# A change to a kernel

A Trainium2 kernel in Tile. Each change is traced through the code before it is run; then its result is given, and at the end why.

## The inputs

From the reference program:

~~~python
D_MODEL = 1024
BATCH = 1
SEQ = 512
DEPTH = 2
N_EVEN = (DEPTH + 1) // 2
N_ODD = DEPTH // 2
EPS = 1e-6
NEG_INF = -1e30
Q_BLOCK = 128
FOX_WIDTH = D_MODEL // 2
FOX_HEAD_DIM = 64
FOX_HEADS = FOX_WIDTH // FOX_HEAD_DIM
SC_WIDTH = D_MODEL - FOX_WIDTH
SC_GROUPS = SC_WIDTH // 64
SC_K = 3
AB_IN = 3 * FOX_WIDTH + FOX_HEADS + 3 * SC_WIDTH
LRU_WIDTH = D_MODEL
LRU_BW = 256
LRU_BLOCKS = LRU_WIDTH // LRU_BW
RG_CONV_K = 4
RG_C = 8.0
RG_MIN_RAD = 0.9
RG_MAX_RAD = 0.999
MEM_LEN = 256
MEM_HEADS = 4
MEM_HEAD_DIM = D_MODEL // MEM_HEADS
D_FF = ((8 * D_MODEL // 3 + 255) // 256) * 256
D_MIX = D_MODEL
POOL_WIDTH = D_MIX // 4
POOL_WINDOWS = (2, 4, 8, 16)
POOL_GROUP_DIM = POOL_WIDTH // len(POOL_WINDOWS)
NSA_WIDTH = D_MIX - POOL_WIDTH
N_Q_HEADS = 8
HEAD_DIM = NSA_WIDTH // N_Q_HEADS
N_KV_GROUPS = 2
HEADS_PER_GROUP = N_Q_HEADS // N_KV_GROUPS
KV_WIDTH = N_KV_GROUPS * HEAD_DIM
N_BRANCHES = 3
CMP_STRIDE = 16
CMP_BLOCK = 2 * CMP_STRIDE
SLC_BLOCK = 64
WINDOW = 512
def setup_inputs(seed=0):
    out = dict(first_inputs(seed))
    for name, value in second_inputs(seed + 1).items():
        if name != "x":
            out[name + "_2"] = value
    return out
def setup_inputs(seed=0):
    import zlib
    import numpy as np
    out = dict(_drawn_inputs(seed))
    spreads = {}
    factors = {'g_mix_post': 2.668,
     'g_cross_pre': 3.039,
     'g_cross_post': 2.722,
     'g_ffn_pre': 2.776,
     'g_ffn_post': 3.911,
     'c_conv_b': 3.164,
     'c_b_a': 39.359,
     'c_b_i': 8.0,
     'pool_scale_2': 22.623,
     'cmp_pos_k_2': 90.331,
     'cmp_k_w1_2': 2.841,
     'cmp_k_w2_2': 2.874,
     'cmp_pos_v_2': 33.072,
     'ln1_b_2': 3.445,
     'b_gate_2': 2.855}
    for name, (base, spread) in spreads.items():
        noise = np.random.default_rng([zlib.crc32(name.encode()), seed]).standard_normal(out[name].shape)
        drawn = base * np.exp(spread * noise) if base else spread * noise
        out[name] = jnp.asarray(drawn.astype(out[name].dtype))
    for name, factor in factors.items():
        out[name] = (out[name] * factor).astype(out[name].dtype)
    return out
~~~

## The kernel

This version passes the check below. Parts that the changes do not touch are left out, as marked.

~~~python
from contextlib import ExitStack
import numpy as np
import concourse.bass as bass
import concourse.tile as tile
from concourse import mybir
from concourse._compat import with_exitstack
F32 = mybir.dt.float32
F32R = mybir.dt.float32r
AF = mybir.ActivationFunctionType
OP = mybir.AluOpType
AX = mybir.AxisListType
P = 128
T = 512
NT = T // P
D = 1024
ND = D // P
DEPTH = 2
MEM = 256
NEG = -1e30
RMS_EPS = 1e-6
LN_EPS = 1e-5
ALPHA = (2.0 * DEPTH) ** 0.25
DFF = 2816
PARTS = ((0, 8), (8, 7), (15, 7))
FOXW = 512
HD2 = 96
GELU_C = 0.044715
GELU_S = 0.7978845608028654
UNIT = 512
AHEAD = 4
LOADS = 2
WBUFS = AHEAD + 4
HALF = T // 2
HALVES = ((0, HALF), (HALF, T))
TAIL = 4
J = dict(pre=(0, 0, 2, 4), post=(0, 1, 0, 5), lead=2, behind=(1, 2, 4), boost=1)
GROUPED = 2
PACK = ((0, 0, 96, 0, 0), (1, 64, 32, 0, 96), (1, 0, 64, 1, 0), (2, 0, 64, 1, 64), (2, 64, 32, 2, 96), (3, 0, 96, 2, 0))
ROWS = [((k * P, P, 0),) for k in range(ND)]
# ... lines 40 to 60 left out
        ent.append(((n,), ND, lambda i, n=n: _cols(i[n][0])))
# ... lines 62 to 83 left out
    at, o = {}, 0
    for key, n, _ in ent:
        at[key] = (o, n)
# ... lines 87 to 107 left out
        self.stage, self.parts, self.high, self.held = {}, {}, [], set()
        self.behind = lambda: None
        self.on = nc.vector
# ... lines 111 to 119 left out
                s = pool.tile([P, UNIT], F32, tag="ws", bufs=LOADS + 1, name=f"ws{i}")
# ... lines 121 to 127 left out
            h = pool.tile([P, UNIT], F32R, tag="wh", bufs=WBUFS, name=f"wh{i}")
            l = pool.tile([P, UNIT], F32R, tag="wl", bufs=WBUFS, name=f"wl{i}")
# ... lines 130 to 144 left out
    def take(self, key, hold=False, ahead=AHEAD):
        i = self.used
        if hold:
            self.held.add(i)
        if self.record:
            self.order.append(key)
            self._ahead(i + 1, i + 1)
        else:
            assert self.order[i] == key, (i, key, self.order[i])
            self._low(i + ahead - 1)
            self._ahead(i + 1 + ahead + LOADS, i + 1 + ahead)
        self._low(i)
        self.used += 1
        self.behind()
        h, l = self.parts.pop(i)
        return (h, l, i) if hold else (h, l)
    def release(self, units):
        self.held -= {u[2] for u in units}
def _run_all(gen):
    try:
        while True:
            next(gen)
    except StopIteration as e:
        return e.value
def _weave(main, fill, rate):
    due = 0.0
    for _ in main:
        due += rate
        while due >= 1.0:
            due -= 1.0
            next(fill, None)
    for _ in fill:
        pass
class _Stages:
    def __init__(self):
        self.live = []
    def tick(self):
        self.live = [g for g in self.live if next(g, self) is not self]
    def add(self, gen):
        if next(gen, self) is not self:
            self.live.append(gen)
# ... lines 186 to 190 left out
        self.c, self.rhs, self.rows, self.parts, self.n = core, rhs, rows, parts, len(keysets)
        self.keys = list(zip(*keysets))
        self.at = [(i, j) for i, keys in enumerate(self.keys) for j in range(_width(keys[0]) // P)]
# ... lines 194 to 201 left out
        (t0, t1), r = self.parts[part], self.rows[k]
        b = [x[:, t0:t1] for x in self.rhs(k)]
        w = slice(P * j, P * j + P)
        for ps, u in zip(self.pss, self.units[i]):
# ... lines 206 to 208 left out
class _Products:
    def __init__(self, core, keys, rhs, rows, grouped):
        self.c, self.keys, self.rhs, self.rows, self.grouped = core, keys, rhs, rows, grouped
# ... lines 212 to 217 left out
    def early(self, chunks, there):
        c, behind = self.c, [None, None]
        for k in chunks + [None, None]:
# ... lines 221 to 231 left out
            behind = [k, last]
# ... lines 233 to 239 left out
    def tail(self):
        c, tiles, K = self.c, {}, len(self.rows)
        for half, (t0, t1) in enumerate(HALVES):
            for m in range(ND - TAIL, ND):
# ... lines 244 to 246 left out
                at = [(u, slice(P * j, P * j + P)) for u, key in zip(units, self.keys(m)) for j in range(_width(key) // P)]
# ... lines 248 to 254 left out
class _Squares:
    def __init__(self, core):
        self.c, self.parts = core, None
    def add(self, m, src, t0, t1):
        c, act = self.c, self.c.nc.scalar.activation
        if self.parts is None:
            self.parts = [c.t("acc", 2), c.t("sq", 2)]
        if m in (0, ND - 1):
            act(self.parts[m > 0][:, t0:t1], src, AF.Square)
            return
        acc, sq = self.parts[0][:, t0:t1], c.t()[:, t0:t1]
        act(sq, src, AF.Square)
        c.nc.gpsimd.tensor_tensor(acc, acc, sq, op=OP.add)
class _Rms:
    def __init__(self, core, gp, g, summed=False):
        self.c, self.gp, self.g, self.summed = core, gp, g, summed
        self.y2, self.x2, self.r, self.R = _Squares(core), _Squares(core), {}, {}
    def tile(self, m, ps, t0, t1):
        c, nc = self.c, self.c.nc
        y, src = c.y[:, m, t0:t1], ps[:, t0:t1]
        if self.summed:
            nc.vector.scalar_tensor_tensor(y, src, 0.5, y, op0=OP.mult, op1=OP.add)
            self.y2.add(m, y, t0, t1)
        else:
# ... lines 279 to 291 stand in the diff
        for half, (t0, t1) in enumerate(HALVES):
            for k in range(ND):
                x, t, hh = c.x[:, k, t0:t1], c.t()[:, t0:t1], c.hh[:, k, t0:t1]
                nc.vector.scalar_tensor_tensor(t, c.y[:, k, t0:t1], self.gp[:, k:k + 1], self.R[half],
# ... lines 296 to 304 left out
    def _low(self, k, t0, t1):
        c, nc, g = self.c, self.c.nc, self.g
        x, hh, hl = c.x[:, k, t0:t1], c.hh[:, k, t0:t1], c.hl[:, k, t0:t1]
# ... lines 308 to 310 left out
        else:
            nc.vector.scalar_tensor_tensor(hl, x, g[:, k:k + 1], hh.bitcast(F32), op0=OP.mult, op1=OP.subtract)
            self.x2.add(k, x, t0, t1)
# ... lines 314 to 320 stand in the diff
        if self.scale is None:
            nc.vector.tensor_tensor(x, src, x, op=OP.add)
        else:
            nc.vector.scalar_tensor_tensor(x, src, self.scale, x, op0=OP.mult, op1=OP.add)
        if m == 0:
            return
        if m == 1:
            mean = c.ps("Y")
            nc.tensor.matmul(mean, c.avg, c.x[:, 0], start=True, stop=True)
            shift = c.keep(mean)
            for k in range(ND):
                on = nc.vector if k < 2 else nc.gpsimd
                on.tensor_tensor(c.x[:, k], c.x[:, k], shift, op=OP.subtract)
            self.d = [c.t("acc", 2), c.x[:, ND - 1]]
            nc.vector.tensor_tensor(self.d[0], c.x[:, 0], x, op=OP.add)
            self.x2.add(0, c.x[:, 0], 0, T)
        elif m < ND - 1:
            d = self.d[0][:, t0:t1]
            nc.gpsimd.tensor_tensor(d, d, x, op=OP.add)
# ... lines 340 to 371 stand in the diff
                else:
                    nc.scalar.activation(c.hh[:, k, t0:t1], t, AF.Identity, scale=g, bias=b)
                    if rest:
                        self._low(*rest)
                    rest = k, f, t0, t1
# ... lines 377 to 384 left out
class _Core:
    def __init__(self, ctx, tc, w, pv, ramp, xT, memT, out, order, record):
# ... lines 387 to 389 left out
        _, at, npv = _params()
        const = ctx.enter_context(tc.tile_pool(name="const", bufs=1))
        main = ctx.enter_context(tc.tile_pool(name="main", bufs=1))
        wpool = ctx.enter_context(tc.tile_pool(name="weights", bufs=1))
# ... lines 394 to 401 left out
        self.pv = lambda *key: pvt[:, at[key][0]:at[key][0] + at[key][1]]
        self.memT, self.ramp = memT, ramp
        xv = xT.rearrange("(c p) t -> p c t", p=P)
        self.W = _Weights(nc, wpool, w, order, record)
        self.bg = _Stages()
        self.W.behind = self.bg.tick
# ... lines 408 to 412 left out
        self.ones = const.tile([P, P], F32, name="ones")
# ... lines 414 to 416 left out
        self.half = const.tile([P, 4], F32, name="half")
        nc.vector.memset(self.half, -0.5)
        self.ident = self.pv("ident")
# ... lines 420 to 426 left out
    def t(self, tag="t", bufs=5, w=T, dt=F32):
        return self.tmp.tile([P, w], dt, tag=tag, bufs=bufs, name=tag)
    def s(self, w=8):
        return self.tmp.tile([P, 8], F32, tag="s", bufs=24, name="s")[:, :w]
    def ps(self, tag="ps"):
        return self.psum.tile([P, T], F32, tag=tag, bufs=6 if tag == "ps" else 2, name=tag)
    def lo(self, out, src, hi):
        self.nc.vector.tensor_tensor(out, src, hi.bitcast(F32), op=OP.subtract)
    def hi(self, out, src, scale=1.0):
        self.nc.scalar.activation(out, src, AF.Copy, scale=scale)
# ... lines 437 to 442 left out
    def mm3(self, ps, a, b, start, stop):
        (ah, al), (bh, bl) = a, b
        mm = self.nc.tensor.matmul
        mm(ps, ah, bh, start=start, stop=False)
        mm(ps, ah, bl, start=False, stop=False)
        mm(ps, al, bh, start=False, stop=stop)
    def h(self, k, rows=P, c0=0, c1=T):
        return self.hh[:rows, k, c0:c1], self.hl[:rows, k, c0:c1]
    def lin(self, keys, rhs, rows, M=P, N=T, tag="ps"):
        ps = None
        k, K = 0, len(rows)
        for key in keys:
            yield "unit"
            ps = ps or self.ps(tag)
            wh, wl = self.W.take(key)
            for j in range(_width(key) // P):
                r = rows[k]
                c = slice(P * j, P * j + M)
                self.mm3(ps[:M, :N], (wh[:r, c], wl[:r, c]), rhs(k), k == 0, k == K - 1)
                k += 1
        return ps
    def lin_keys(self, name, idx, c0, cn=P):
        return [_kt(name, idx, _full(k0, 4), c0, cn) for k0 in (0, 4)]
# ... lines 466 to 468 left out
    def diag(self, col, n):
        d = self.t("diag", 1)[:, :n * P]
        shape = [P, n, P]
        self.nc.vector.tensor_tensor(d.rearrange("p (n q) -> p n q", q=P), self.ident[:, None, :].to_broadcast(shape),
                                     col[:, :, None].to_broadcast(shape), op=OP.mult)
        return d
    def spread(self, d):
        ps = self.ps("Y")[:, :d.shape[-1]]
        self.nc.tensor.matmul(ps, self.ones, d, start=True, stop=True)
        return ps
    def bcast(self, col, n):
        return self.spread(self.diag(col, n))
    def compact(self, ps, accs, n, j0=0):
        for j in range(n):
            for i, a in enumerate(accs):
                w = slice((j0 + j) * P, (j0 + j + 1) * P)
                self.nc.tensor.matmul(ps[:, j:j + 1], a[:, w], self.ones[:, :1], start=i == 0, stop=i == len(accs) - 1)
    def rpow(self, ps, n):
        v, r = self.s(n), self.s(n)
        self.nc.vector.tensor_scalar(v, ps[:, :n], 1.0 / D, RMS_EPS, op0=OP.mult, op1=OP.add)
        self.nc.gpsimd.tensor_tensor(r, v, self.half[:, :n], op=OP.pow)
        return r
    def rstd(self, accs, n=NT):
# ... lines 492 to 497 stand in the diff
        r = self.rstd(sums)
        d = self.diag(r, NT)
        ps = _run_all(products)
        return ps, r, self.spread(d)
    def keep(self, ps, w=T, tag="R", bufs=2):
        r = self.t(tag, bufs)
        self.nc.scalar.activation(r[:, :w], ps[:, :w], AF.Copy)
        return r
    def prenorm(self, g):
        sums = _Squares(self)
# ... lines 508 to 514 left out
    def join(self, products, post, first, hooks={}):
        for m, ps in products.full():
            if m in hooks:
                hooks[m]()
            post.tile(m, ps, 0, T)
        tail = products.tail()
        for _ in range(TAIL):
            _, m, ps = next(tail)
            if m in hooks:
                hooks[m]()
            post.tile(m, ps, 0, HALF)
        steps, done = post.steps(), 0
        def advance(n):
            nonlocal done
            while done < n:
                next(steps)
                self.W.boost()
                done += 1
        for j, (_, m, ps) in enumerate(tail):
            advance(J["pre"][j])
            post.tile(m, ps, HALF, T)
            self.W.boost(J['boost'])
# ... lines 537 to 553 stand in the diff
                advance(min(n + J['lead'], ND if n <= J['behind'][2] else 2 * ND + 1))
                group.step(half, k)
                if half == 0 and k in behind:
                    behind[k](1)
        return group.pss
    def out(self, name, idx, rows, order, rhs=None, grouped=GROUPED):
        keys = lambda m: [tuple((name, idx, r, n, m * P, P, to, P * j) for j, k in enumerate(order[k0:k0 + 4])
                                for r, n, to in rows[k]) for k0 in (0, 4)]
# ... lines 562 to 564 left out
    def ffn(self, l, gate, up, down, first, sums, done, post, nxt):
        nc = self.nc
        def hidden(pg, pu, hh, hl, R):
            th, a, b = self.t(), self.t(), self.t()
# ... lines 569 to 577 left out
            if R is not None:
                nc.vector.tensor_tensor(b, b, R, op=OP.mult)
# ... lines 580 to 582 left out
        R = None
        with self.tc.tile_pool(name="ffn", bufs=1) as pool:
            for p, (j0, n) in enumerate(PARTS):
                hh = pool.tile([P, 8, T], F32R, tag="hidh", name=f"hidh{p}")
                hl = pool.tile([P, 8, T], F32R, tag="hidl", name=f"hidl{p}")
# ... lines 588 to 595 stand in the diff
                self.bg.flush()
                keys = lambda m: [_kt(down, l, _full(j0 + k0, min(4, n - k0)), m * P, P) for k0 in range(0, n, 4)]
                rhs = lambda k: (hh[:, k], hl[:, k])
                if p < len(PARTS) - 1:
                    for m in range(ND):
                        done(m, p, _run_all(self.lin(keys(m), rhs, [P] * n)))
            return self.join(_Products(self, keys, rhs, [P] * n, 0), post, nxt)
    def ffn1(self, l, first, state, post, nxt):
# ... lines 604 to 621 left out
        self.gen, self.due = gen, 0.0
# ... lines 623 to 632 left out
def _pipe(jobs, ready=lambda n: None, fills=()):
    live, n = [], 0
    jobs = list(jobs)
    while n < len(jobs) or live:
        work = []
        for fill, due in fills:
# ... lines 639 to 645 left out
        for job in list(live):
            now = next(job, None)
# ... lines 648 to 651 left out
        for _, f in sorted(work, key=lambda w: w[0]):
            f()
        n += 1
# ... lines 655 to 661 stand in the diff
        def start():
            box["s"] = scores()
        def largest():
            nc.vector.tensor_reduce(m, box["s"][:, :n], axis=AX.X, op=OP.max, negate=True)
            aside()
        def exp():
            p = box["p"] = self.pool.tile([P, n], F32, tag=f"p{n}" if self.chunks == 2 else "p",
                                              bufs=self.probs, name="p")
            nc.scalar.activation(p, box["s"][:, :n], AF.Exp, bias=m, accum_out=z)
        def factor():
            p = box["p"]
# ... lines 673 to 679 stand in the diff
            if not turned:
                w = self.stride * (self.chunks - 1) + T
                turned[:] = [self.pool.tile([P, w], F32R, tag=f"pt{x}", name=f"pt{x}") for x in "hl"]
            box["src"] = box["t"][:, :n].rearrange("p (k q) -> p k q", q=P)
            box["view"] = []
            for pt in turned:
                base = pt[:, i * P:i * P + P]
                box["view"].append(bass.AP(tensor=base.tensor, offset=base.offset,
# ... lines 688 to 692 left out
        for _ in range(self.probs - 4):
# ... lines 694 to 696 left out
        if last is not None:
            values, take = last
# ... lines 699 to 715 left out
def fox(c, state):
    nc = c.nc
    name = "ab_w_in"
    with c.tc.tile_pool(name="fox", bufs=1) as pool:
# ... lines 720 to 728 left out
        pv = [c.ps() for _ in range(NT)]
        pf = c.ps()
        f0 = 3 * FOXW
        rows = [P] * ND
# ... lines 733 to 746 left out
            ps = c.ps("Y")
# ... lines 748 to 764 left out
            ps = c.ps("Y")
# ... lines 766 to 776 left out
        ps, r, R = c.factor(state, c.lin(c.lin_keys(name, 0, 0), c.h, rows))
        R = c.keep(R)
        Rs = c.t("R", 2)
        nc.scalar.activation(Rs, R, AF.Copy, scale=64 ** -0.5)
# ... lines 781 to 786 left out
        def project(p, ps=None):
# ... lines 788 to 831 left out
        order, taken = [4, 5, 6, 7, 0, 1, 2, 3], {4, 5, 6, 7}
        products = c.out("ab_w_out", 0, ROWS, order)
# ... lines 834 to 836 left out
        at = _Attention(c, pool, 384, NT, 4)
        mv, pt, box = {}, {}, {}
# ... lines 839 to 853 left out
            def values():
                ps = box[h] = c.ps("Y")
                w = slice(p * P, p * P + P)
                for k in range(NT):
                    c.mm3(ps[:, k * P:], (vh[:, k, w], vl[:, k, w]), at.keys(turned, k, k * P), k == 0, k == NT - 1)
            def take():
                half = slice(64 * a, 64 * a + 64)
                nc.scalar.activation(c.y[half, p], box.pop(h)[half], AF.Copy)
                if a == 1:
                    taken.add(p)
            return at.tile(scores, i, n, turned, None, (values, take) if i == NT - 1 else None)
        fill = _Fill(filling())
# ... lines 866 to 878 left out
class _Memory:
# ... lines 880 to 899 left out
        self.state = [acc]
    def sums(self):
        c = self.c
        r = c.rstd(self.state, 2)
        self.rk = self.pool.tile([P, 2], F32, name="rk")
        c.nc.vector.tensor_copy(self.rk, r)
        self.d = c.diag(r, 2)
    def factors(self):
        c = self.c
        self.R = self.pool.tile([P, MEM], F32, name="Rm")
        c.nc.scalar.activation(self.R, c.spread(self.d), AF.Copy)
        self.k, self.v, self.raw = {}, {}, {}
    def project(self, h):
# ... lines 913 to 925 left out
        pv = []
        for k0 in range(0, ND, 2):
            yield "unit"
            pv = pv or [c.ps(), c.ps()]
            wh, wl = c.W.take(tuple(("w_xkv", self.l, (k0 + j) * P, P, D + h * 256, 256, 0, 256 * j) for j in range(2)))
# ... lines 931 to 951 left out
        pv = self.raw.pop(h)[1]
# ... lines 953 to 960 left out
def cross(c, l, mem, first, state, pool):
    nc = c.nc
    rows = [P] * ND
    q = {}
    qk = lambda m: c.lin_keys("w_xq", l, m * P)
    def keep_q(h, m, ps, low):
# ... lines 967 to 970 left out
        nc.vector.tensor_tensor(t, ps, Rs, op=OP.mult)
        c.hi(qh, t)
        yield
        low.tensor_tensor(ql, t, qh.bitcast(F32), op=OP.subtract)
    def between(products):
        yield
        next(products)
        yield
        next(products)
# ... lines 980 to 986 stand in the diff
        c.bg.add(keep_q(j // 2, j % 2, ps, nc.gpsimd))
        next(fill)
        if j == 1:
            c.bg.add(mem.take_k(0))
    _run_all(fill)
    c.bg.add(mem.take_v(0))
    products = c.out("w_xo", l, ROWS, list(range(ND)))
# ... lines 994 to 1009 left out
    at = _Attention(c, pool, T, 2)
    pt, box, taken = {}, {}, set()
    def job(h, i):
        turned = pt.setdefault(h, [])
        def scores():
# ... lines 1015 to 1021 left out
        def values():
            box[h] = [c.ps("Y") for _ in range(2)]
            for d in range(2):
                w = slice(d * P, d * P + P)
                for k in range(2):
                    c.mm3(box[h][d], [x[:, k, w] for x in mem.v[h]], at.keys(turned, k, 0), k == 0, k == 1)
        def take():
            for d, ps in enumerate(box.pop(h)):
                nc.scalar.activation(c.y[:, 2 * h + d], ps, AF.Copy)
                taken.add(2 * h + d)
        return at.tile(scores, i, MEM, turned, None, (values, take) if i == NT - 1 else None)
    fill = _Fill(filling())
# ... lines 1034 to 1041 left out
    fill.due = 2.0
# ... lines 1043 to 1047 left out
def rglru(c, first, state):
    nc = c.nc
    rows = [P] * ND
    with c.tc.tile_pool(name="lru", bufs=1) as pool:
# ... lines 1052 to 1058 left out
        def factors():
            e, s2 = c.s(), c.s()
            nc.scalar.activation(e, c.pv("c_lam"), AF.Abs)
            nc.scalar.activation(e, e, AF.Exp, scale=-1.0)
            yield
            yield from log1p_exp(c, sp, e, s2)
            nc.vector.tensor_scalar(e, c.pv("c_lam"), -1.0, 0.0, op0=OP.mult, op1=OP.max)
            nc.vector.tensor_tensor(sp, sp, e, op=OP.add)
            nc.vector.tensor_scalar(m4, sp, -4.0, None, op0=OP.mult)
            nc.vector.tensor_scalar(m2, sp, -2.0, None, op0=OP.mult)
            nc.vector.tensor_scalar(ba, c.pv("c_b_a"), 0.5, None, op0=OP.mult)
            nc.vector.tensor_scalar(bi, c.pv("c_b_i"), 0.5, None, op0=OP.mult)
# ... lines 1071 to 1090 left out
        def gates(b):
            th = {}
            for n in ("c_w_a", "c_w_i"):
                key = tuple((n, (0, b), k * P, P, m * P, P, 0, (2 * m + k) * P) for m in range(2) for k in range(2))
                wh, wl = c.W.take(key)
# ... lines 1096 to 1130 left out
        def gate(m, ps, later=0):
            v = c.y[:, m]
            nc.vector.tensor_tensor(v, ps, R, op=OP.mult)
            for _ in range(later + 1):
                yield
            s = c.t()
            nc.scalar.activation(s, v, AF.Square, scale=GELU_C ** 0.5)
            yield
            nc.vector.scalar_tensor_tensor(s, s, 1.0, v, op0=OP.add, op1=OP.mult)
            yield
            nc.scalar.activation(s, s, AF.Tanh, scale=GELU_S)
# ... lines 1142 to 1149 stand in the diff
            c.bg.add(convolve(m, ps if m == 0 else project(D, m)))
            if m in (3, 5, 7):
                gates(m // 2 - 1)
# ... lines 1153 to 1155 left out
        products = c.out("c_w_out", 0, ROWS, list(range(ND)), rhs, 3)
# ... lines 1157 to 1165 left out
        def last(k):
# ... lines 1167 to 1187 left out
def nsa(c, l, first, post, nxt):
    nc = c.nc
    name = "w_in_2"
    rows = [P] * ND
    H = slice(0, HD2)
    scale = HD2 ** -0.5
    with c.tc.tile_pool(name="nsa", bufs=1) as pool:
# ... lines 1195 to 1202 left out
        products = c.out("w_out_2", l, [_pieces(256 + 4 * HD2 * g, t) for g in range(2) for t in range(3)]
                         + [((0, P, 0),), ((P, P, 0),)], [6, 7, 0, 1, 2, 3, 4, 5])
        q = {}
        def keep(t, ps=None):
            if ps is None:
                ps = yield from c.lin(c.packed(name, l, SW, t), c.h, rows)
            to = [([x[f:f + n, s % 2, 32:] for x in ks] if s < 2 else [x[f:f + n, s % 2] for x in kw], ps[r:r + n])
                  for s, f, n, u, r in PACK if u == t]
            def take():
                yield
                for (h, lw), src in to:
                    c.hi(h, src)
                yield
                for (h, lw), src in to:
                    c.lo(lw, src, h)
            c.bg.add(take())
        def queries(j):
# ... lines 1220 to 1235 left out
        with c.tc.tile_pool(name="cmp", bufs=1) as cmp:
# ... lines 1237 to 1250 left out
            def blocks(kv, half):
                pos = c.pv(("cmp_pos_k_2", "cmp_pos_v_2")[kv], l)
                ab[kv][half] = [cmp.tile([P, 16, 62], F32R, tag=f"b{half}{x}", name=f"b{half}{x}") for x in "hl"]
                for g in range(2):
                    c.bg.add(block(2 * kv + g, ab[kv], pos, half))
            def compress(kv, n, then):
                ps = c.ps()
                for l0 in range(0, 32, 4):
                    yield "unit"
                    wh, wl = c.W.take(_kt(n, l, _full(l0, 4, 0, HD2), 0, HD2))
                    for i in range(l0, l0 + 4):
                        w = slice(P * (i - l0), P * (i - l0) + HD2)
                        c.mm3(ps[:62, :HD2], [x[H, i % 16] for x in ab[kv][i // 16]], (wh[H, w], wl[H, w]), i == 0, i == 31)
                    if l0 % 16 == 12 and kv == 0:
# ... lines 1265 to 1285 stand in the diff
            def keys_out(hg):
                ps = c.ps()
                nc.tensor.matmul(ps[H, :64], c.pv("cmp_k_w2_2", l)[H], hg[H].rearrange("p g n -> p (g n)"),
                                 start=True, stop=True)
                yield
                src = ps[H, :64].rearrange("p (g n) -> p g n", g=2)
                c.hi(ks[0][H, :, :32], src, 0.5)
                yield
                nc.vector.scalar_tensor_tensor(ks[1][H, :, :32], src, 0.5, ks[0][H, :, :32].bitcast(F32),
                                               op0=OP.mult, op1=OP.subtract)
                done.append(True)
            def values_out(hg):
# ... lines 1298 to 1314 left out
            def values(t, ps):
                gt = gates[:, t]
                c.hi(v[0][:, t], ps[:, :384])
                nc.vector.tensor_tensor(gt, ps[:, 384:408], c.pv("b_gate", l), op=OP.add)
                yield
                c.lo(v[1][:, t], ps[:, :384], v[0][:, t])
                nc.scalar.activation(gt, gt, AF.Tanh, scale=0.5)
                yield
                nc.vector.tensor_scalar(gt, gt, 1.0, 0.5, op0=OP.add, op1=OP.mult)
            def pool_sums(m, ps):
                z = [cmp.tile([P, 16 + T], F32, tag=f"z{i}", name=f"z{i}") for i in range(2)]
# ... lines 1326 to 1332 stand in the diff
                    yield
                    src, dst = z[cur], z[1 - cur]
                    r = slice(part, P)
                    nc.vector.tensor_tensor(dst[r, 16:], src[r, 16:], src[r, 16 - w:16 + T - w], op=OP.add)
                    if part:
                        nc.vector.tensor_copy(dst[:part, 16:], src[:part, 16:])
# ... lines 1339 to 1345 stand in the diff
                yield
                dd = [cmp.tile([P, T], F32R, tag=f"d{x}", name=f"d{x}") for x in "hl"]
# ... lines 1348 to 1351 left out
            pooled = {}
            def pools(m):
# ... lines 1354 to 1391 stand in the diff
                n = (i + 1) * P
                br = {"s": 1, "w": 2}[b]
                turned = pt.setdefault((h, b), [])
                box = {}
                def scores():
                    S = box["s"] = c.ps()
                    w = slice(i * P, n)
                    qt = [x[H, w] for x in q[h]]
                    kt, o = ([x[H, g] for x in kw], 0) if b == "w" else ([x[H, g] for x in ks], 32)
                    if b == "s" and i == 0:
                        es[h] = ap.tile([P, NT, 32], F32, tag="e", bufs=2, name="e")
# ... lines 1403 to 1409 left out
                def aside():
# ... lines 1411 to 1414 left out
                def values():
                    if b == "s":
                        yp[h] = c.ps("Y")
                    ps = yp[h]
                    w = slice(192 * (br - 1) + HD2 * g, 192 * (br - 1) + HD2 * g + HD2)
                    for k in range(NT):
                        c.mm3(ps[H, k * P:], [x[:, k, w] for x in v], at.keys(turned, k, k * P), b == "s" and k == 0,
                              b == "w" and k == NT - 1)
                def take():
                    if b == "w":
                        for s, f, m, t, r in PACK:
                            if s == h % 4:
                                nc.scalar.activation(c.y[r:r + m, 3 * g + t], yp[h][f:f + m], AF.Copy)
# ... lines 1428 to 1434 stand in the diff
                bc = lambda x: x[:, :, None].to_broadcast([P, NT, 32])
                pc = [ap.tile([P, P], F32R, tag=f"pc{x}", bufs=2, name=f"pc{x}") for x in "hl"]
                box = {}
                def largest():
                    e = box["e"] = es[h]
                    box["f"] = e.rearrange("p t n -> p (t n)")
                    nc.vector.tensor_reduce(m, e, axis=AX.X, op=OP.max)
                    nc.vector.tensor_tensor(e, e, bc(m), op=OP.subtract)
                def factor():
                    e = box["e"]
                    nc.vector.tensor_tensor(box["f"], box["f"], c.pv("cmul"), op=OP.mult)
                    nc.vector.tensor_reduce(z, e, axis=AX.X, op=OP.add)
                    nc.vector.tensor_scalar(z, z, 1e-30, None, op0=OP.max)
                    nc.vector.reciprocal(z, z)
# ... lines 1449 to 1455 stand in the diff
                        c.mm3(yp[h][H, i * P:i * P + P], [x[:, i] for x in vc[g]], pc, False, False)
                yield [(MAX, largest)]
                yield []
                yield [(EXP, lambda: nc.scalar.activation(box["f"], box["f"], AF.Exp))]
                yield []
                yield [(AFTER, factor)]
# ... lines 1462 to 1483 left out
def _program(c, stages):
    pv = c.pv
# ... lines 1486 to 1488 left out
    def first(i):
# ... lines 1490 to 1492 left out
        lin = c.lin_keys
# ... lines 1494 to 1499 left out
        gate, up = (("w_ffn_gu", 0), ("w_ffn_gu", DFF)) if kind == "ffn1" else (
            (f"ffn{1 + (kind == 'ffn2b')}_w_{n}_2", 0) for n in ("gate", "up"))
        return [keys for j in range(2) for keys in c.ffn_keys(l, gate, up, j)]
    state, pss = c.prenorm(pv("g_mix_pre", 0)), None
    pools = ExitStack()
    for i, (kind, l) in enumerate(kinds):
        end = i == len(kinds) - 1
        if kind in ("fox", "rglru"):
            products = fox(c, state) if kind == "fox" else rglru(c, pss, state)
# ... lines 1509 to 1528 left out
        state = post.x2.parts
# ... lines 1530 to 1539 left out
    _, _, npv = _params()
    dram = lambda n, shape, kind="ExternalInput": nc.dram_tensor(n, shape, F32, kind=kind).ap()
    w = dram("w", (units, P, UNIT))
    pv = dram("pv", (P, npv))
# ... lines 1544 to 1551 left out
    ent, at, npv = _params()
    pv = np.zeros((P, npv), np.float32)
# ... lines 1554 to 1565 left out
~~~

## The check

Each version is built for the chip and then run in the instruction-level simulator with its race detector on. The run must end, and the outputs must be finite and agree with the reference within bounds. A version can fail by a data race, a semaphore race, a deadlock, NaN or inf, wrong values, a read of memory that it has not written, or a refusal by the build. The simulator fills memory that was never written with NaN and refuses most reads of bytes that still belong to an earlier tile. Tile gives a tile its slot at its first write; tiles of one tag take their slots in the order in which the code first writes them, while other ready work may be reordered; a deadlock over slots is found when the kernel is built.

## Change 1, to the kernel above

~~~diff
--- before.py
+++ after.py
@@ -279,13 +279,15 @@
             self.y2.add(m, src, t0, t1)
             nc.scalar.activation(y, src, AF.Copy)
     def sums(self, half):
-        self.ps = self.c.ps()
-        self.c.compact(self.ps, self.y2.parts, 2, 2 * half)
+        self.ps = self.c.ps("Y")[:, :HALF]
+        self.c.total(self.ps, self.y2.parts, *HALVES[half])
     def factors(self, half):
         c = self.c
-        self.d = c.diag(c.rpow(self.ps, 2), 2)
-    def spread(self, half):
-        self.R[half] = self.c.spread(self.d)
+        if half == 0:
+            self.all = c.t("R", 2)
+        t0, t1 = HALVES[half]
+        self.R[half] = self.all[:, t0:t1]
+        c.power(self.R[half], self.ps)
     def steps(self):
         c, nc, g = self.c, self.c.nc, self.g
         rest = None
@@ -314,7 +316,7 @@
 class _LayerNorm:
     def __init__(self, core, g, b, scale=None, out=None):
         self.c, self.g, self.b, self.scale, self.out = core, g, b, scale, out
-        self.x2, self.rc, self.RC = _Squares(core), {}, {}
+        self.x2, self.MR = _Squares(core), {}
     def tile(self, m, ps, t0, t1):
         c, nc = self.c, self.c.nc
         x, src = c.x[:, m, t0:t1], ps[:, t0:t1]
@@ -340,32 +342,31 @@
         self.x2.add(m, x, t0, t1)
     def sums(self, half):
         c = self.c
-        ps = self.ps = c.ps()
-        c.compact(ps[:, :2], self.d, 2, 2 * half)
-        c.compact(ps[:, 2:4], self.x2.parts, 2, 2 * half)
+        ps = self.ps = c.ps("Y")
+        c.total(ps[:, :HALF], self.d, *HALVES[half])
+        c.total(ps[:, HALF:], self.x2.parts, *HALVES[half])
     def factors(self, half):
         c, nc, ps = self.c, self.c.nc, self.ps
-        d, e, v, rc = c.s(2), c.s(2), c.s(2), c.s(4)
-        nc.vector.tensor_scalar(d, ps[:, :2], 1.0 / D, None, op0=OP.mult)
-        nc.vector.tensor_scalar(e, ps[:, 2:4], 1.0 / D, LN_EPS, op0=OP.mult, op1=OP.add)
-        nc.vector.tensor_tensor(v, d, d, op=OP.mult)
-        nc.vector.tensor_tensor(v, e, v, op=OP.subtract)
-        nc.gpsimd.tensor_tensor(rc[:, :2], v, c.half[:, :2], op=OP.pow)
-        nc.vector.tensor_tensor(rc[:, 2:4], d, rc[:, :2], op=OP.mult)
-        self.dg = c.diag(rc, 4)
-    def spread(self, half):
-        self.RC[half] = self.c.spread(self.dg)
+        if half == 0:
+            self.all = c.t("diag", 1), c.t("R", 2)
+        t0, t1 = HALVES[half]
+        M, R = self.MR[half] = [x[:, t0:t1] for x in self.all]
+        nc.vector.tensor_scalar(M, ps[:, :HALF], 1.0 / D, None, op0=OP.mult)
+        nc.vector.tensor_tensor(R, M, M, op=OP.mult)
+        nc.vector.scalar_tensor_tensor(R, ps[:, HALF:], 1.0 / D, R, op0=OP.mult, op1=OP.subtract)
+        nc.vector.tensor_scalar(R, R, LN_EPS, None, op0=OP.add)
+        c.root(R)
     def steps(self):
         c, nc = self.c, self.c.nc
         rest = None
         for half, (t0, t1) in enumerate(HALVES):
-            R, C = self.RC[half][:, :HALF], self.RC[half][:, HALF:]
+            M, R = self.MR[half]
             for k in range(ND):
                 g, b = self.g[:, k:k + 1], self.b[:, k:k + 1]
                 both = c.t()
                 t, f = both[:, :HALF], both[:, HALF:]
-                nc.vector.tensor_tensor(t, c.x[:, k, t0:t1], R, op=OP.mult)
-                nc.vector.tensor_tensor(t, t, C, op=OP.subtract)
+                nc.vector.tensor_tensor(t, c.x[:, k, t0:t1], M, op=OP.subtract)
+                nc.vector.tensor_tensor(t, t, R, op=OP.mult)
                 nc.gpsimd.tensor_scalar(f, t, g, b, op0=OP.mult, op1=OP.add)
                 if self.out is not None:
                     nc.sync.dma_start(self.out[k * P:(k + 1) * P, t0:t1], f)
@@ -492,6 +493,21 @@
         ps = self.ps("Y")
         self.compact(ps, accs, n)
         return self.rpow(ps, n)
+    def total(self, ps, accs, t0, t1):
+        for i, a in enumerate(accs):
+            self.nc.tensor.matmul(ps, self.ones, a[:, t0:t1], start=i == 0, stop=i == len(accs) - 1)
+    def power(self, out, ps):
+        self.nc.vector.tensor_scalar(out, ps, 1.0 / D, RMS_EPS, op0=OP.mult, op1=OP.add)
+        self.root(out)
+    def root(self, out):
+        self.nc.gpsimd.tensor_tensor(out, out, self.half[:, :1].to_broadcast(out.shape), op=OP.pow)
+    def scale(self, sums, products):
+        next(products)
+        next(products)
+        ps, R = self.ps("Y"), self.t("R", 2)
+        self.total(ps, sums, 0, T)
+        self.power(R, ps)
+        return _run_all(products), R
     def factor(self, sums, products):
         next(products)
         next(products)
@@ -537,17 +553,14 @@
             if j == 0:
                 post.sums(0)
                 post.factors(0)
-            elif j == 1:
-                post.spread(0)
             advance(J["post"][j])
         if first is None:
             post.sums(1)
             post.factors(1)
-            post.spread(1)
             advance(2 * ND + 1)
             return None
         group = _Group(self, first, self.h, [P] * ND, HALVES)
-        behind = dict(zip(J['behind'], (post.sums, post.factors, post.spread)))
+        behind = {J['behind'][0]: lambda h: (post.sums(h), post.factors(h))}
         for half in range(2):
             for k in range(ND):
                 n = half * ND + k
@@ -588,8 +601,8 @@
                 rows = [P] * ND
                 tiles = [keys for j in range(n) for keys in self.ffn_keys(l, gate, up, j0 + j)]
                 if sums is not None and p == 0:
-                    ps, _, R = self.factor(sums, self.lin(tiles[4], self.h, rows))
-                    first, R = first + [ps], self.keep(R)
+                    ps, R = self.scale(sums, self.lin(tiles[4], self.h, rows))
+                    first = first + [ps]
                 for j in range(n):
                     pg, pu = (first.pop(0) if first else _run_all(self.lin(tiles[2 * j + i], self.h, rows)) for i in range(2))
                     self.bg.add(hidden(pg, pu, hh[:, j], hl[:, j], R))
@@ -655,7 +668,7 @@
 class _Attention:
     def __init__(self, core, pool, stride, chunks, probs=5):
         self.c, self.pool, self.stride, self.chunks, self.probs = core, pool, stride, chunks, probs
-    def tile(self, scores, i, n, turned, gate=None, last=None, aside=lambda: None):
+    def tile(self, scores, i, n, turned, gate=None, last=None, aside=lambda: None, room=None):
         c, nc = self.c, self.c.nc
         m, z, r = c.s(1), c.s(1), c.s(1)
         box = {}
@@ -673,7 +686,7 @@
             nc.vector.reciprocal(r, z)
             nc.gpsimd.tensor_scalar(p, p, r, 1.0 if gate is None else gate, op0=OP.mult, op1=OP.mult)
         def turn():
-            ps = box["t"] = c.ps()
+            ps = box["t"] = (room or c.ps)()
             for k in range(n // P):
                 nc.tensor.transpose(ps[:, k * P:(k + 1) * P], box["p"][:, k * P:(k + 1) * P], c.ident)
         def high():
@@ -980,7 +993,7 @@
         next(products)
     fill = mem.project(0)
     next(fill)
-    _, _, R = c.factor(state, between(fill))
+    _, R = c.scale(state, between(fill))
     Rs = c.t("R", 2)
     nc.scalar.activation(Rs, R, AF.Copy, scale=1.0 / 16)
     for j, ps in enumerate(first):
@@ -1142,8 +1155,7 @@
             yield
             nc.vector.scalar_tensor_tensor(v, s, 1.0, v, op0=OP.add, op1=OP.mult)
         c.bg.add(factors())
-        ps, _, R = c.factor(state, c.lin(c.lin_keys("c_w_in", 0, D), c.h, rows))
-        R = c.keep(R)
+        ps, R = c.scale(state, c.lin(c.lin_keys("c_w_in", 0, D), c.h, rows))
         for m in range(4):
             c.bg.add(gate(m, first[m], 3 * m))
         for m in range(ND):
@@ -1265,21 +1277,24 @@
                         blocks(1, l0 // 16)
                 c.bg.add(gelu(ps[:62, :HD2], hg[kv], then))
             def gelu(x, to, then):
-                s, th, y = (c.t()[:62, :HD2] for _ in range(3))
+                s = c.t()[:62, :HD2]
                 yield
                 nc.scalar.activation(s, x, AF.Square, scale=GELU_C ** 0.5)
                 yield
                 nc.vector.scalar_tensor_tensor(s, s, 1.0, x, op0=OP.add, op1=OP.mult)
                 yield
-                nc.scalar.activation(th, s, AF.Tanh, scale=GELU_S)
-                yield
-                nc.vector.scalar_tensor_tensor(y, th, 1.0, x, op0=OP.add, op1=OP.mult)
+                nc.scalar.activation(s, s, AF.Tanh, scale=GELU_S)
+                yield
+                nc.vector.scalar_tensor_tensor(s, s, 1.0, x, op0=OP.add, op1=OP.mult)
+                yield
+                yield
                 yield
                 yield
                 ps = c.ps()
-                nc.tensor.transpose(ps[H, :62], y, c.ident[:62, :62])
+                nc.tensor.transpose(ps[H, :62], s, c.ident[:62, :62])
                 yield
                 nc.scalar.activation(to[H, :, :31], ps[H, :62].rearrange("p (g n) -> p g n", g=2), AF.Copy)
+                yield
                 yield
                 yield
                 yield from then(to)
@@ -1326,7 +1341,7 @@
                 for x in z:
                     nc.gpsimd.memset(x[:, :16], 0.0)
                 nc.scalar.activation(z[0][:, 16:], ps, AF.Copy)
-                u = c.t()
+                u = cmp.tile([P, T], F32, tag="u", name="u")
                 nc.scalar.activation(u, ps, AF.Copy)
                 cur = 0
                 for w, part in ((1, 0), (2, 64)) if m == 0 else ((1, 0), (2, 0), (4, 0), (8, 64)):
@@ -1339,7 +1354,7 @@
                     cur = 1 - cur
                 yield
                 win = z[cur][:, 16:]
-                d = c.t()
+                d = z[1 - cur][:, 16:]
                 nc.vector.scalar_tensor_tensor(d, win, c.pv("invw")[:, m:m + 1], u, op0=OP.mult, op1=OP.subtract)
                 nc.vector.tensor_tensor(d[:, :16], win[:, :16], c.pv("rc16")[:, 16 * m:16 * m + 16], op=OP.mult)
                 nc.vector.tensor_tensor(d[:, :16], d[:, :16], u[:, :16], op=OP.subtract)
@@ -1354,38 +1369,41 @@
                 ps = yield from c.lin(c.lin_keys(name, l, m * P), c.h, rows)
                 c.bg.add(pool_sums(m, ps))
             def mix(m):
+                yield "unit"
                 wh, wl = c.W.take(tuple(("pool_w_2", (l, 2 * m + i), 0, 64, 0, 64, 64 * i, 64 * i) for i in range(2)))
                 while m not in pooled:
                     c.bg.tick()
                 ps = c.ps()
                 c.mm3(ps, (wh[:, :P], wl[:, :P]), pooled[m], True, True)
                 nc.scalar.activation(c.y[:, 6 + m], ps, AF.Copy, scale=c.pv("pool_scale", l)[:, m:m + 1])
+            def projected():
+                pv = [c.ps() for _ in range(NT)]
+                for k in range(ND):
+                    yield "unit"
+                    wh, wl = c.W.take(((name, l, k * P, P, 1600, 192, 0, 0), (name, l, k * P, P, 1984, 192, 0, 192),
+                                       (name, l, k * P, P, 2176, 24, 0, 384)))
+                    for t in range(NT):
+                        c.mm3(pv[t][:, :408], c.h(k, P, t * P, t * P + P), (wh[:, :408], wl[:, :408]), k == 0, k == ND - 1)
+                for t in range(NT):
+                    c.bg.add(values(t, pv[t]))
             def dense():
-                yield from queries(0)
-                yield from pools(1)
+                for gen in DENSE:
+                    yield from gen
+            def compressed_both():
+                yield "unit"
+                yield from compress(0, "cmp_k_w1_2", keys_out)
+                yield from compress(1, "cmp_v_w1_2", values_out)
+            DENSE = [pools(0), keep(1), keep(2), mix(0), pools(1), projected(), queries(0), mix(1)]
             blocks(0, 0)
             blocks(0, 1)
             _run_all(keep(0, first[3]))
-            _run_all(keep(1))
-            _run_all(pools(0))
-            pv = [c.ps() for _ in range(NT)]
-            for k in range(ND):
-                wh, wl = c.W.take(((name, l, k * P, P, 1600, 192, 0, 0), (name, l, k * P, P, 1984, 192, 0, 192),
-                                   (name, l, k * P, P, 2176, 24, 0, 384)))
-                for t in range(NT):
-                    c.mm3(pv[t][:, :408], c.h(k, P, t * P, t * P + P), (wh[:, :408], wl[:, :408]), k == 0, k == ND - 1)
-            for t in range(NT):
-                c.bg.add(values(t, pv[t]))
-            _weave(dense(), compress(0, "cmp_k_w1_2", keys_out), 2.0)
-            mix(0)
-            _weave(keep(2), compress(1, "cmp_v_w1_2", values_out), 4.0)
-            mix(1)
+            _weave(dense(), compressed_both(), 1.0)
             while not done:
                 c.bg.tick()
             assert len(c.bg.live) == 1
         with c.tc.tile_pool(name="attend", bufs=1) as ap:
             at = _Attention(c, ap, 384, NT)
-            pt, yp, es, taken = {}, {}, {}, {6, 7}
+            pt, yp, es, beside, taken = {}, {}, {}, {}, {6, 7}
             adds = c.pv("cadd").rearrange("p (t n) -> p t n", n=32)
             def job(h, b, i):
                 g = h // 4
@@ -1428,7 +1446,8 @@
                         if h % 4:
                             taken.add(3 * g + h % 4 - 1)
                 gate = gates[:, i, 3 * h + br:3 * h + br + 1]
-                return at.tile(scores, i, n, turned, gate, (values, take) if i == NT - 1 else None, aside)
+                return at.tile(scores, i, n, turned, gate, (values, take) if i == NT - 1 else None, aside,
+                               (lambda: beside.pop(h)) if (b, i) == ("w", 1) else None)
             def compressed(h):
                 g = h // 4
                 m, z = c.s(4), c.s(4)
@@ -1449,7 +1468,8 @@
                     nc.vector.tensor_tensor(z, z, gates[:, :, 3 * h], op=OP.mult)
                     nc.vector.tensor_tensor(e, e, bc(z), op=OP.mult)
                 def turn():
-                    box["t"] = c.ps()[:, :P]
+                    beside[h] = c.ps()
+                    box["t"] = beside[h][:, 2 * P:3 * P]
                     nc.tensor.transpose(box["t"], box["f"], c.ident)
                 def values():
                     for i in range(NT):
~~~

### Trace

1. Hunks in order.
- `_Rms.sums`/`factors`: PSUM tag `Y` instead of `ps`. The factor now fills a [P,256] slice of an SBUF tile of tag `R`, and `spread` goes.
- `_LayerNorm`: totals go to `Y`. M sits in tag `diag` (1 slot) and R in tag `R` (2 slots). `steps` computes (x-M)*R.
- `_Core`: new `total`, `power`, `root`, `scale`.
- `join`: the spread calls go, and `behind` has one entry.
- `ffn`, `cross`, `rglru`: `scale` replaces `factor`.
- `_Attention.tile`: `room` picks the PSUM tile for the turn.
- `gelu`: works in place in one `t` tile, with more yields.
- `pool_sums`: `u` moves to pool `cmp`, and `d` goes into `z[1 - cur]`.
- `nsa`: one weave of `DENSE` against `compressed_both`.
- Attend part: `beside[h]` shares a bank between the compressed turn and tile ("w",1).

2. `total` issues `matmul(ps, self.ones, a[:, t0:t1], ...)`. Both operands are F32 in SBUF and the output is [128,256] or [128,512] in one bank. All-ones weights put the column sum in every partition, which the old compact, diag and spread produced together. In LayerNorm, `ps[:, :HALF]` is a complete group before `ps[:, HALF:]` starts. The second start clears has_written bits for the bank, not data (the Trainium skill, PSUM page), so the first sum survives. No group is left open.

3. Are the new operands legal? `power` has VectorE read one PSUM input into SBUF. `root` is GpSimd with `out` in SBUF and `self.half[:, :1].to_broadcast(out.shape)`, a step-0 read of a column that memset to -0.5 wrote. No PSUM reaches GpSimd. `scalar_tensor_tensor(R, ps[:, HALF:], 1.0 / D, R, ...)` has one PSUM input and one SBUF input. Same-element in-place use is harmless.

4. LayerNorm values: M = sum/D, R = M², then sq/D - M², then +1e-5, then the power -0.5. The old code gave x*r - d*r and the new gives (x-d)*r, the same number. `M, R = self.MR[half] = [...]` stores the list and also unpacks it.

5. Does `steps` meet a missing factor? For half 0, `sums(0)` and `factors(0)` run at j=0. `pre` is (0,0,2,4) and `post` is (0,1,0,5), so the first advance comes after them at j=1. For half 1, `behind` fires at k=1. While n <= 4 the cap is ND=8, and the half-1 body opens only at the ninth step, from n=5. `self.R[1]` and `self.MR[1]` exist by then.

6. Can the slots of `R` and `diag` block? In a LayerNorm join, `shift` (tag R) is last read at m=1, and `self.all` comes at half 1, j=0. The ffn R is last read in `hidden`, and `c.bg.flush()` stands before the join. In cross, R and Rs take two slots, and R is finished once Rs is written. The rglru R took the same slot before through `keep`. M holds `diag` from factors(0) to the end of `steps`. Within that stretch the printed `join` calls no hook, since hooks run only in `full` and in the half-0 tail, so no `c.diag` enters. The `Y` tile of each `sums` is drained by its own `factors`.

7. `pool_sums`: is z[1-cur] free? After the last round cur flips, so win=z[cur] is the last result and z[1-cur] only its consumed source. `d` starts at column 16 and overwrites nothing read later. The single `u`, `z` and `dd` slots are shared by m=0 and m=1. mix(0), which ticks until 0 is in `pooled` and then reads it, stands before pools(1) in `DENSE`. All m=0 readers are therefore traced first.

8. Weave by hand, rate 1. Main yields: pools(0) 1-2, keep(1) 3-4, keep(2) 5-6, mix(0) 7, pools(1) 8-9, projected 10-17, then queries. Fill call 1 meets the extra `yield "unit"`, call 2 the first unit of compress(0), and call 3 does the first take and reads ab[0][0]. Ticks before that read: two takes of pools(0), then the fill's own take, three in all. Are the blocks written by then? The body of `block` is left out. The added leading yield gives it one more pair of turns, and three ticks would serve an add/hi/lo stage. The printed lines do not close this further.

9. PSUM tag `ps`, 6 slots. Fill call 10 ends compress(0) and adds gelu(0), whose x is one tile. Projected k=0 writes four, making 5. Fill call 11 writes the tile of compress(1), making 6. gelu(0) ticks: 1 square, 2 stt, 3 tanh, 4 stt (the last read of x), 8 transpose. Its transpose tile is first written after x is finished, so 6 again. Its copy is at tick 9 and `keys_out` writes at tick 12, again 6. The `values` stages read their banks at add and at the next tick. Fill call 18 supplies that tick. The count never reaches seven.

10. `blocks(1, 1)` is added at l0=28 of compress(0). compress(1) first needs half 1 at l0=16, its fifth take, with about ten ticks between. Closed unless `block` is far longer than its use suggests.

11. `assert len(c.bg.live) == 1`. gelu(0) reaches `done` around tick 14, inside projected, so the while loop adds no tick. gelu(1) is added at call 18 and needs 12 ticks before `then`. With the remaining queries takes plus the take of mix(1) it is still live, giving one. Does the last stage of queries(0) also live? Only the tick of mix(1) follows it. A one-yield stage ends there, and a two-yield stage would trip the assert. The lines of `queries` are left out, so this stays a build risk.

12. `beside[h]`: the compressed transpose writes columns 256:384. Tile ("w",1) has n=256, transposes into 0:256 and reads only `[:, :n]`. Columns are disjoint and nothing accumulates. Tile orders same-bank accesses of two engines within a tensor. The pop needs compressed(h).turn traced first; the job order is left out. The lambda takes h from the parameter of `job`, so it is bound properly.

13. In-place gelu: `activation(s, s, Tanh)` and stt(s, s, 1.0, x) work element by element. The transpose reads [62,96] of `s`, all written. The take order is recorded by the same deterministic code.

14. Weighing: no certain fault appears. Open risks, in order, are the live-stage assert, the early block read and the order of the pop, all resting on unseen lines. The riskiest new access is the shared `beside[h]` bank, closed by `box["t"] = beside[h][:, 2 * P:3 * P]` against n=256. The slot counts fit exactly at six. The forecast is a pass.

Verdict before the run: it passes the check (chance of passing: 70 in 100).

### Result

The version passed the check.

## Why change 1 passed

A near version deadlocked:

~~~text
DeadlockException: Deadlock detected!
Tile dh_18936 (needed by I-18938, InstActivation from kernel.py::436) is waiting for a slot of tag 'dh' (without tag= or offset=, a tile's tag is its name) of pool 'cmp' (bufs=1); all of that tag's slots are held by dh_18501.
Tile ws698_19018 (needed by I-19019, InstDMACopy from kernel.py::121) is waiting for a slot of tag 'ws' of pool 'weights' (bufs=3); all of that tag's slots are held by ws695_18951, ws696_18972, ws697_18997.
If the tiles on a line above must be live at the same time, raise bufs= for their tag or give some of them another tag.
  line 1570, in kernel: _build(4096, order, True)
  line 1556, in _build: with tile.TileContext(nc) as tc:
~~~

From that version to this one (the hunks that bear on the fault; 8 others are left out):

~~~diff
--- before.py
+++ after.py
@@ -1358,4 +1370,5 @@
                 c.bg.add(pool_sums(m, ps))
             def mix(m):
+                yield "unit"
                 wh, wl = c.W.take(tuple(("pool_w_2", (l, 2 * m + i), 0, 64, 0, 64, 64 * i, 64 * i) for i in range(2)))
                 while m not in pooled:
@@ -1378,13 +1391,12 @@
                     yield from gen
             def compressed_both():
+                yield "unit"
                 yield from compress(0, "cmp_k_w1_2", keys_out)
                 yield from compress(1, "cmp_v_w1_2", values_out)
-            DENSE = [keep(1), pools(0), projected(), pools(1), keep(2), queries(0)]
+            DENSE = [pools(0), keep(1), keep(2), mix(0), pools(1), projected(), queries(0), mix(1)]
             blocks(0, 0)
             blocks(0, 1)
             _run_all(keep(0, first[3]))
-            _weave(dense(), compressed_both(), .8)
-            mix(0)
-            mix(1)
+            _weave(dense(), compressed_both(), 1.0)
             while not done:
                 c.bg.tick()
~~~

The easiest place to break is the one-slot `cmp` tiles. `dd = [cmp.tile([P, T], F32R, tag=f"d{x}", name=f"d{x}") for x in "hl"]` gives m=0 and m=1 the same `dh` slot, in a pool with `bufs=1`. The m=0 pair is last read by the matmuls of `mix(0)`, through `pooled[m]`. So `mix(0)` must be issued before `pool_sums(1)` writes its `dh`.

The near version broke this. Its `DENSE` ran `keep(1)`, `pools(0)`, `projected()`, `pools(1)`, `keep(2)`, `queries(0)`, and `mix(0)` stood after `_weave`. The message shows the result: an InstActivation (likely the `c.hi` of m=1) needs `dh_18936`, and `dh_18501` holds the slot. The three `ws` slots are full as well. The likely cycle is that ScalarE waits at that write, the weight pipeline behind it stops, and the reader in `mix(0)` needs weights and matmuls that come later.

Here `mix` begins with `yield "unit"` and `DENSE` is `[pools(0), keep(1), keep(2), mix(0), pools(1), projected(), queries(0), mix(1)]`. The loop `while m not in pooled: c.bg.tick()` makes sure that the m=0 stages are finished, and the matmuls follow before `pools(1)` starts. The rule is in the message (a tile waits for its tag's slot) and the order is in the code.

On a chip. No chip run of this version is shown, and a pass in the simulator leaves that open.

The trace in hindsight. The forecast was right. Step 7 decided it: it places `mix(0)` before `pools(1)` and names the shared single slots, which is the near version's fault.

Step 5 is false where it says the half-1 body opens at "the ninth step, from n=5". Five steps are done before the group. With a lead of 2 the counts are 7 at n=5, 8 at n=6 and 9 at n=7, so it opens at n=7. The conclusion stands.

Recounting steps 9 and 10 gives six `ps` slots, the transpose at tick 8, `keys_out` at tick 12 and ten ticks. Steps 8 to 12 rest on left-out lines (`block`, `c.packed`, `queries`, the job order). The pass settles their doubts: no early block read, no tripped assert, no early pop of `beside`.

To carry over. When producers and consumers are reordered in a woven schedule, check for each one-slot tag that the last reader of the old tile is issued before the first write of the next tile.
